# A change to a kernel

A Trainium2 kernel in raw Bass. Each change is traced through the code before it is run; then its result is given, and at the end why.

## The inputs

From the reference program:

~~~python
D_MODEL = 1024
BATCH = 1
SEQ = 256
DEPTH = 2
N_MIXERS = 2
HEAD_DIM = 64
N_HEADS = D_MODEL // HEAD_DIM
N_RWKV = (DEPTH + 1) // 2
N_MOBA = DEPTH // 2
DECAY_LORA = max(32, int(round(1.8 * D_MODEL ** 0.5 / 32)) * 32)
AAA_LORA = max(32, int(round(1.8 * D_MODEL ** 0.5 / 32)) * 32)
GATE_LORA = max(32, int(round(0.6 * D_MODEL ** 0.8 / 32)) * 32)
GN_EPS = HEAD_DIM * 1e-5
MOBA_BLOCK = 256
MOBA_TOPK = 3
Q_CHUNK = 128
ROPE_THETA = 10000.0
D_FF = -(-8 * D_MODEL // (3 * 256)) * 256
ALPHA = (2 * DEPTH) ** 0.25
BETA = (8 * DEPTH) ** -0.25
LN_EPS = 1e-5
DEPTH_2 = 1
N_MEM = 256
D_MIX = D_MODEL
ML_HEADS = 4
ML_DH = D_MIX // 2 // ML_HEADS
ML_W = ML_HEADS * ML_DH
ML_CHUNK = 64
CONV_W = 4
FX_HEADS = 8
FX_DH = (D_MIX - ML_W) // FX_HEADS
FX_W = FX_HEADS * FX_DH
Q_BLOCK = 128
X_HEADS = 4
X_DH = D_MODEL // X_HEADS
D_FF_2 = 4 * D_MODEL
EPS = 1e-6
IN_SIZES = (2 * ML_W, ML_W, ML_W, ML_HEADS, ML_HEADS, FX_W, FX_W, FX_W, FX_HEADS)
def setup_inputs(seed=0):
    out = dict(first_inputs(seed))
    for name, value in second_inputs(seed + 1).items():
        if name != "x":
            out[name + "_2"] = value
    return out
def setup_inputs(seed=0):
    import zlib
    import numpy as np
    out = dict(_drawn_inputs(seed))
    spreads = {}
    factors = {'rwkv_w1': 7.351,
     'rwkv_w2': 7.217,
     'rwkv_a0': 5.047,
     'rwkv_k_k': 7.266,
     'rwkv_k_a': 4.284,
     'rwkv_gn_g': 4.895,
     'rwkv_gn_b': 7.794,
     'ml_conv_b_2': 8.0,
     'ml_b_i_2': 64.0,
     'ml_b_f_2': 31.176,
     'fx_b_f_2': 26.648,
     'ln_x_2': 5.053,
     'ln_mem_2': 3.577}
    for name, (base, spread) in spreads.items():
        noise = np.random.default_rng([zlib.crc32(name.encode()), seed]).standard_normal(out[name].shape)
        drawn = base * np.exp(spread * noise) if base else spread * noise
        out[name] = __import__('jax').numpy.asarray(drawn.astype(out[name].dtype))
    for name, factor in factors.items():
        out[name] = (out[name] * factor).astype(out[name].dtype)
    return out
~~~

## The kernel

This version passes the check below. Parts that the changes do not touch are left out, as marked.

~~~python
from contextlib import ExitStack
import numpy as np
import concourse.bass as bass
from concourse import mybir
F32 = mybir.dt.float32
F32R = mybir.dt.float32r
ALU = mybir.AluOpType
ACT = mybir.ActivationFunctionType
AX_X = mybir.AxisListType.X
P = 128
T = 256
TT = T // P
C = 1024
KT = C // P
HD = 64
NEG = -1.0e30
SLAB = 2048
RAW = 3
WS = 3
# ... lines 20 to 25 left out
GLORA = 160
# ... lines 27 to 104 left out
PARAMS = [("rwkv_mu", 6 * KT), ("rwkv_w0", KT), ("rwkv_a0", KT), ("rwkv_k_k", KT), ("rwkv_k_a", KT),
# ... lines 106 to 108 left out
PCOL = {}
for _name, _n in PARAMS:
    PCOL[_name] = sum(n for _, n in PARAMS[:len(PCOL)])
N_PARAMS = sum(n for _, n in PARAMS)
# ... lines 113 to 119 left out
    at, out = 0, {}
# ... lines 121 to 129 left out
def build(nc, d, out, upto=99):
    plan, first = weight_plan()
    n_slabs = len(plan)
    with ExitStack() as ctx:
        def sb(name, shape, dt=F32, where=None):
            return (where or ctx).enter_context(nc.sbuf_tensor(name, shape, dt))
        def sem(name):
            return ctx.enter_context(nc.semaphore(name))
        ps = ctx.enter_context(nc.psum_tensor("ps", [P, 8, 512], F32))
        w_raw = sb("w_raw", [P, RAW, SLAB])
        w_hi = sb("w_hi", [P, WS, SLAB], F32R)
        w_lo = sb("w_lo", [P, WS, SLAB], F32R)
        x_tm = sb("x_tm", [P, TT, C])
        mix_hi = sb("mix_hi", [P, KT, T], F32R)
        mix_lo = sb("mix_lo", [P, KT, T], F32R)
        cols_b, n_b = const_columns("base")
        base_c = sb("base_c", [P, n_b])
        par = sb("par", [P, N_PARAMS])
# ... lines 148 to 157 left out
        ident = base_c[:, 0:P]
        causal = base_c[:, P:4 * P]
        with ExitStack() as a_rw:
# ... lines 161 to 164 left out
            v_tm = sb("v_tm", [P, TT, C], where=a_rw)
            cols_r, n_r = const_columns("rwkv")
            rw_c = sb("rw_c", [P, n_r], where=a_rw)
            lora_wa = sb("lora_wa", [2 * LORA, T], where=a_rw)
            sw, av, kk = (sb(n, [P, 16, P], where=a_rw) for n in ("sw", "av", "kk"))
            sig_g = sb("sig_g", [P, T], where=a_rw)
            sig_g2 = sb("sig_g2", [GLORA - P, T], where=a_rw)
            with ExitStack() as a:
# ... lines 173 to 179 stand in the diff
            a1 = v_tm[:, 0, KT * LORA:2 * KT * LORA].rearrange("p (k n) -> p k n", k=KT)
            g1 = x_tm[:, :, :].rearrange("p t c -> p (t c)")[:, 0:KT * GLORA].rearrange("p (k n) -> p k n", k=KT)
            with ExitStack() as a:
                dd_m = [sb(f"dd_{n}", [P, TT, 2, 4, HB], where=a) for n in ("a", "b")]
                nt_m, w_m = (sb(n, [P, TT, 4, HB], where=a) for n in ("nt_m", "w_m"))
                off_m = [sb(f"off_{n}", [HB, TT, 4, HB], where=a) for n in ("a", "b")]
                rb = sb("rb", [P, 2, TT, 4, P], where=a)
                akrk_b = sb("akrk_b", [P, TT, 4, 2, P], where=a)
# ... lines 188 to 203 left out
            g_sb, y_sq, y_fm, y_sb = (w_raw[:, 1, 512 * n:512 * n + 512].rearrange("p (a b) -> p a b", a=m)
# ... lines 205 to 211 left out
        def rc(name, lo=0, n=None):
            at, m = cols_r[name]
            return rw_c[:, at + lo:at + (n or m)]
# ... lines 215 to 264 left out
        raw_loaded = [sem(f"raw_loaded{i}") for i in range(RAW)]
        hi_done, lo_done, slab_done = sem("hi_done"), sem("lo_done"), sem("slab_done")
        dve_step, act_step, pool_step = sem("dve_step"), sem("act_step"), sem("pool_step")
        consts_loaded, par_loaded, x_loaded, xt_loaded = (
            sem("consts_loaded"), sem("par_loaded"), sem("x_loaded"), [sem("xt_loaded0"), sem("xt_loaded1")])
        lora1_loaded, lora2_loaded = sem("lora1_loaded"), sem("lora2_loaded")
        out_stored = sem("out_stored")
        eps_set = sem("eps_set")
        def wait_slab(eng, i, r=0, per=0):
            eng.wait_ge(lo_done, i + 1 + r * per)
        def wview(w, i, kind):
            v = w[:, i % WS, :]
# ... lines 277 to 283 stand in the diff
        chain_ready, chain_taken = sem("chain_ready"), sem("chain_taken")
        side_ready, side_act, side_dve = sem("side_ready"), sem("side_act"), sem("side_dve")
        kk2_ready, rkr_ready, cum_ready, exp_done, prep_ready, growth_done, k_scale_ready = (
            sem(n) for n in ("kk2_ready", "rkr_ready", "cum_ready", "exp_done", "prep_ready", "growth_done", "k_scale_ready",))
        inv_ready = [sem(f"inv_ready{t}") for t in range(TT)]
        inv_taken = [sem(f"inv_taken{t}") for t in range(TT)]
        near_taken = [sem(f"near_taken{t}") for t in range(TT)]
        turned_taken = [sem(f"turned_taken{t}") for t in range(TT)]
        yvar_ready, ysd_ready, y_ready, rwkv_lo_done = (
            sem(n) for n in ("yvar_ready", "ysd_ready", "y_ready", "rwkv_lo_done"))
        rate_ready, rate_taken, norm_ready, norm_taken = (
            sem(n) for n in ("rate_ready", "rate_taken", "norm_ready", "norm_taken"))
        bonus_ready, gn_loaded, one_less_set = sem("bonus_ready"), sem("gn_loaded"), sem("one_less_set")
        gate_lora_loaded, kmod_ready, kk_ready, a_ready, ymean_ready, ysq_ready = (
            sem(n) for n in ("gate_lora_loaded", "kmod_ready", "kk_ready", "a_ready", "ymean_ready",
# ... lines 299 to 340 left out
        MIXES = [("r", 0), ("k", 2), ("w", 1), ("a", 4), ("v", 3), ("g", 5)]
        stat_ready, sd_ready, xn_ready, tr_ready, xfm_ready, xhi_ready, xlo_ready, xtm_ready = (
            sem(n) for n in ("stat_ready", "sd_ready", "xn_ready", "tr_ready", "xfm_ready", "xhi_ready",
                             "xlo_ready", "xtm_ready"))
        gain_loaded = sem("gain_loaded")
        ffn_act, ffn_taken, hid_hi_done, hid_ready = (
            sem(n) for n in ("ffn_act", "ffn_taken", "hid_hi_done", "hid_ready"))
        p_taken = sem("p_taken")
        late_loaded = sem("late_loaded")
        rot_ready, rope_done, scores_ready, masked_ready, exp_ready, p_ready, pt_ready, pt_taken = (
            sem(n) for n in ("rot_ready", "rope_done", "scores_ready", "masked_ready", "exp_ready", "p_ready",
                             "pt_ready", "pt_taken"))
        o_ready, o_taken, o_lo_done = sem("o_ready"), sem("o_taken"), sem("o_lo_done")
        conv_ready, silu_ready, gate_mm, gate_abs, gate_ln, gate_rows, gate_tr, gate_cols, em_ready = (
            sem(n) for n in ("conv_ready", "silu_ready", "gate_mm", "gate_abs", "gate_ln", "gate_rows", "gate_tr",
                             "gate_cols", "em_ready"))
        row_ready, row_taken, w_ready, ml_var, ml_sd, ml_ready, ml_tr, ml_fm = (
            sem(n) for n in ("row_ready", "row_taken", "w_ready", "ml_var", "ml_sd", "ml_ready", "ml_tr", "ml_fm"))
        bank_done = sem("bank_done")
        rstd_ready, xn0_ready, xn_act, xn_dve = sem("rstd_ready"), sem("xn0_ready"), sem("xn_act"), sem("xn_dve")
        mem_loaded, final_ready = sem("mem_loaded"), sem("final_ready")
# ... lines 362 to 399 left out
        def pcol(name, n=0):
            return par[:, PCOL[name] + n:PCOL[name] + n + 1]
        def chain(eng, s):
            count = [0]
            def link(ins):
                count[0] += 1
                ins.then_inc(s, 1)
                eng.wait_ge(s, count[0])
# ... lines 408 to 410 left out
        def _(sp):
            def load_g(g):
                at = slice(256 * g, 256 * g + 256)
                for dst, src in ((g2, d["g2"][0:P]), (g2b, d["g2"][P:GLORA])):
                    sp.dma_start(dst[:, :], src[:, at]).then_inc(gate_lora_loaded, 16)
                if g:
                    sp.wait_ge(y_ready, g)
                for dst, src in ((gn_g, d["gn_g"]), (gn_b, d["gn_b"])):
                    sp.dma_start(dst[:, :], src[:, at].partition_broadcast(P)).then_inc(gn_loaded, 16)
# ... lines 420 to 431 stand in the diff
                    sp.wait_ge(mix_lo_done, 4)
                    load_g(0)
            for g in range(1, 4):
                if g == 3:
                    sp.wait_ge(chain_ready, chain_at(2, C_Y1) + 1)
                    sp.dma_start(x_tm[:, :, :], d["x"]).then_inc(x_loaded, 16)
                sp.wait_ge(side_ready, side_at(g - 1, S_G) + 1)
                load_g(g)
                if g == 1:
                    load(17)
            sp.wait_ge(rwkv_lo_done, 3)
            load(16)
            rounds = (n_slabs - 18) // 6
            with sp.Fori(0, rounds) as r:
# ... lines 446 to 449 left out
            for n, (t, at) in enumerate(((0, slice(0, C)), (1, slice(0, 512)), (1, slice(512, C)))):
                sp.wait_ge(final_ready, n + 1)
                sp.dma_start(out[:, t, at], xn[:, t, at]).then_inc(out_stored, 16)
            sp.wait_ge(out_stored, 48)
        @block.scalar
        def _(act):
            link = chain(act, act_step)
            def hi(i, r=0, per=0):
                if i >= n_slabs:
                    return
                act.wait_ge(raw_loaded[i % RAW], 16 * (i // RAW + 1) + r * (16 * per // RAW))
                if i >= WS:
                    act.wait_ge(slab_done, i - WS + 1 + r * per)
                nc.scalar.copy(w_hi[:, i % WS, :], w_raw[:, i % RAW, :]).then_inc(hi_done, 1)
            def take_proj(i):
                act.wait_ge(slab_done, i + 1)
                n, g = i // 4, i % 4
                if n == 2:
                    nc.scalar.copy(v_tm[:, :, 256 * g:256 * g + 256],
                                   ps[:, v_bank(i), :].rearrange("p (a b) -> p a b", a=2)).then_inc(proj_taken, 1)
                else:
                    dst = (r_fm, k_fm)[n]
                    nc.scalar.copy(dst[:, 4 * g:4 * g + 4, :],
                                   ps[:, i % 4, :].rearrange("p (a b) -> p a b", a=4)).then_inc(proj_taken, 1)
                if i < 9:
                    hi(i + WS)
# ... lines 476 to 499 stand in the diff
            def chain_bank(g, k):
                n = chain_at(g, k)
                act.wait_ge(chain_ready, n + 1)
                return ps[:, n % 2, :]
            def side(g, k):
                n = side_at(g, k)
                act.wait_ge(side_ready, n + 1)
                return ps[:, side_bank(n), :]
            def squares(g):
                act.wait_ge(mixed_ready, 7)
                act.wait_ge(proj_taken, 5 + g)
                for m in range(2):
                    at = slice(4 * g + 2 * m, 4 * g + 2 * m + 2)
                    ins = nc.scalar.activation(k_squared[:, at, :], k_fm[:, at, :], ACT.Square,
                                               scale=pcol("rwkv_k_k", 2 * g + m))
                ins.then_inc(kk2_ready, 1)
            def key_scale(g):
# ... lines 517 to 520 left out
                for m in range(2):
                    ins = nc.scalar.activation(kmod[:, 2 * m:2 * m + 2, :], av[:, 4 * g + 2 * m:4 * g + 2 * m + 2, :], ACT.Identity,
                                               scale=pcol("rwkv_k_a", 2 * g + m),
                                               bias=one_less_ka[:, 2 * g + m:2 * g + m + 1])
                ins.then_inc(k_scale_ready, 1)
            def growth(g):
# ... lines 527 to 530 left out
                nc.scalar.activation(mid_plus[:, :], cum[:, :, P // 2 - 1], ACT.Copy, scale=DECAY)
                link(nc.scalar.activation(mid_minus[:, :], cum[:, :, P // 2 - 1], ACT.Copy, scale=-DECAY))
# ... lines 533 to 547 left out
            def hi_half(i, q):
                act.wait_ge(raw_loaded[i % RAW], 16 * (i // RAW + 1))
                act.wait_ge(slab_done, i - WS + 1)
                at = slice(1024 * q, 1024 * q + 1024)
                ins = nc.scalar.copy(w_hi[:, i % WS, at], w_raw[:, i % RAW, at])
                if q:
                    ins.then_inc(hi_done, 1)
            def take_rates(g):
                for q, (name, dst) in enumerate((("rwkv_w0", sw), ("rwkv_a0", av))):
                    act.wait_ge(rate_ready, 2 * g + q + 1)
                    z = ps[:, RATE_BANKS[g][q], :]
                    for m in range(2):
                        ins = nc.scalar.activation(dst[:, 4 * g + 2 * m:4 * g + 2 * m + 2, :], z[:, T * m:T * m + T].rearrange(
                            "p (t c) -> p t c", t=2), ACT.Sigmoid, bias=pcol(name, 2 * g + m))
# ... lines 562 to 566 left out
            def side_step(g, k):
                z = side(g, k)
                if k == S_BON:
                    ins = nc.scalar.copy(bon[:, g, :], z[:, 0:8])
                elif k == S_BK:
                    ins = nc.scalar.copy(bk_tm[:, :, :, :].rearrange("p a b c -> p (a b c)"), z)
                elif k == S_G:
                    if g == 0:
                        act.wait_ge(lo_done, 14)
                    ins = nc.scalar.copy((g_sb if g < 3 else g_last)[:, :, :], z.rearrange("p (a b) -> p a b", a=2))
                else:
# ... lines 578 to 581 left out
                    nc.scalar.copy((y_fm if g < 3 else y_last_fm)[:, :, f], z)
                    ins = nc.scalar.copy(mix_hi[:, 2 * g:2 * g + 2, f], z)
                ins.then_inc(side_act, 1)
            def chain_step(g, k):
                z = chain_bank(g, k)
                low, high = slice(0, HB), slice(HB, P)
                if k in (C_U0, C_U1):
                    ins = nc.scalar.copy(u_m[low, :], z[low, 0:256])
                elif k in (C_V0, C_V1):
                    ins = nc.scalar.copy(u_m[high, :], z[high, 0:256])
                elif k in (C_SA0, C_SA1):
                    ins = nc.scalar.copy(sa_m[low, k == C_SA1, :], z[low, 0:256])
                elif k in (C_SB0, C_SB1):
                    ins = nc.scalar.copy(sa_m[high, k == C_SB1, :], z[high, 0:256])
                elif k == C_ST:
                    for m in range(2):
                        ins = nc.scalar.activation(state[:, m, :], z[:, HD * m:HD * m + HD], ACT.Copy,
                                                   scale=sdec[:, g, m:m + 1])
                else:
                    t = int(k == C_Y1)
                    ins = nc.scalar.copy((y_sb if g < 3 else y_last)[:, 4 * t:4 * t + 4, :], z[:, 0:256].rearrange("p (h c) -> p h c", h=4))
                ins.then_inc(chain_taken, 1)
            def take_near(g):
                n = side_at(g, S_NT)
                act.wait_ge(side_ready, n + 1)
                nc.scalar.copy(nt_m[:, :, :, :].rearrange("p t h c -> p (t h c)"), ps[:, side_bank(n), :]).then_inc(side_act, 1)
            def take_turned(g, slot, t):
                act.wait_ge(inv_taken[t], SLOTS * g + slot + 1)
                nc.scalar.copy(by_bank(dd_m[g % 2][:, t, 1]), level_banks(t, 1)).then_inc(turned_taken[t], 1)
# ... lines 611 to 618 left out
            act.wait_ge(lora1_mm, 2)
# ... lines 620 to 625 left out
            take_proj(5)
            decay(0)
            squares(1)
            take_proj(6)
            squares(2)
            take_norm(1)
            take_proj(7)
            take_norm(2)
            squares(3)
            take_proj(8)
            take_norm(3)
            take_near(0)
            take_proj(9)
            for g in range(4):
                for slot in range(SLOTS):
# ... lines 641 to 650 left out
                    if g < 3:
                        if slot == 0:
                            key_scale(g + 1)
                        elif slot == 1:
                            growth(g + 1)
                        elif slot == 3:
                            decay(g + 1)
                        elif slot == NEAR_SLOT:
                            take_near(g + 1)
                    if (g, slot) == (0, 7):
                        take_proj(10)
                    elif (g, slot) == (0, 9):
                        take_proj(11)
# ... lines 664 to 666 left out
            for k in LAST_CHAIN:
                chain_step(3, k)
                if k == C_ST:
                    hi(first["rwkv_o"] + WS)
                elif k == C_U1:
                    last_deviation(0)
                elif k == C_SA1:
                    side_step(3, S_G)
                elif k == C_V1:
                    side_step(2, S_YT)
            side_step(3, S_YT)
            hi(first["rwkv_o"] + 1 + WS)
            last_deviation(1)
            side_step(3, S_YU)
            def after(i, r=0, per=0):
                hi(i + WS, r, per)
# ... lines 683 to 702 left out
            def normalized(q, t, src):
# ... lines 704 to 708 left out
                else:
                    ins = nc.scalar.activation(xn[:, t, at], src[:, t, at], ACT.Copy, scale=rstd[:, t:t + 1])
                ins.then_inc(xn_act if t else xn0_ready, 1)
            def to_features(q, k):
                name, g_at, b_at, e, mean = NORMS[q]
                act.wait_ge(tr_ready, KT * FM_NORMS.index(q) + 2 * (k // 2) + 2)
                if q not in BY_PARTS and q != 5:
                    return nc.scalar.activation(x_hi[:, k, :], feature_tile(q, k), ACT.Copy, scale=pcol(g_at[0], g_at[1] + k))
                if b_at:
                    return nc.scalar.activation(x_fm[:, k, :], feature_tile(q, k), ACT.Identity,
                                                scale=pcol(g_at[0], g_at[1] + k), bias=pcol(b_at[0], b_at[1] + k))
                return nc.scalar.activation(x_fm[:, k, :], feature_tile(q, k), ACT.Copy, scale=pcol(g_at[0], g_at[1] + k))
            def high_part(k, n):
                nc.scalar.copy(x_hi[:, k:k + n, :], x_fm[:, k:k + n, :]).then_inc(xhi_ready, n)
# ... lines 723 to 775 left out
            def ffn(name):
                s0, n, h0, per, rounds = FFN[name]
                slabs = per * (2 if name == "ff2" else 3)
                def step(j, r=0):
                    up, down = ffn_slabs(name, j)
                    if j < n:
# ... lines 782 to 793 left out
                        nc.scalar.copy(hid_hi[:, j % 2, :], hid[:, j % 2, :]).then_inc(hid_hi_done, 1)
# ... lines 795 to 807 left out
            def take(n, i, dst, scale=1.0):
                act.wait_ge(slab_done, i + 1)
                nc.scalar.activation(dst, ps[:, n % 3, :].rearrange("p (a b) -> p a b", a=2), ACT.Copy,
# ... lines 811 to 819 left out
            def take_pt(u, dst, n):
                act.wait_ge(pt_ready, u + 1)
                nc.scalar.copy(dst[:, u % 4, 0:n], ps[:, 4 + u % 4, 0:n]).then_inc(pt_taken, 1)
            def take_o(o, bank, o_sb, f2, ready=None):
# ... lines 824 to 826 left out
                z = ps[:, bank, :].rearrange("p (a b) -> p a b", a=2)
                nc.scalar.copy(o_sb[:, :, :], z)
                nc.scalar.copy(mix_hi[:, f2, :], z).then_inc(o_taken, 1)
            load_gain("mix", 0, 0)
# ... lines 831 to 867 left out
            load_gain("mix", 1, 2)
# ... lines 869 to 889 left out
            nc.scalar.copy(tc[:, :, :], ps[:, 3, 0:P].rearrange("p (a b) -> p a b", a=2)).then_inc(gate_cols, 1)
# ... lines 891 to 907 left out
            def take_memory(n):
# ... lines 909 to 912 left out
                nc.scalar.copy(dst, z).then_inc(p_taken, 1)
# ... lines 914 to 934 left out
            for b in range(2):
                act.wait_ge(ml_fm, b + 1)
                nc.scalar.copy(mix_hi[:, 2 * b:2 * b + 2, :], se_o[:, :, :]).then_inc(o_taken, 1)
# ... lines 938 to 965 left out
        def _(pool):
# ... lines 967 to 979 left out
            def outputs(g):
# ... lines 981 to 983 left out
                plink(tt(y_sb[:, :, :], y_sb[:, :, :], along(ymean[:, :], HD), ALU.subtract))
                tt(y_sq[:, :, :], y_sb[:, :, :], y_sb[:, :, :], ALU.mult).then_inc(ysq_ready, 1)
                pool.wait_ge(yvar_ready, g + 1)
                plink(nc.gpsimd.tensor_scalar(yrs[:, :], yvar[:, :], 1.0 / HD, GN_EPS, ALU.mult, ALU.add))
# ... lines 988 to 995 left out
                plink(tt(flat(y_sb), flat(y_sb), over(gn_b[:, :], TT), ALU.add))
                plink(tt(flat(y_sb), flat(y_sb), flat(y_sq), ALU.add))
# ... lines 998 to 1015 left out
            plink(tt(offset, offset, over(gn_b[:, :], TT), ALU.add))
# ... lines 1017 to 1019 left out
            def gain_offset(q, t, n):
                at = slice(512 * n, 512 * n + 512)
                plink(nc.gpsimd.tensor_tensor(x_tm[:, t, at], xn[:, t, at], gain[:, 0, at], ALU.mult))
                ins = nc.gpsimd.tensor_tensor(x_tm[:, t, at], x_tm[:, t, at], gain[:, 1, at], ALU.add)
# ... lines 1024 to 1036 left out
        def _(dve):
            link = chain(dve, dve_step)
            V = nc.vector
            for n, e in enumerate((LN_EPS, GN_EPS, RMS_EPS)):
                ins = V.memset(eps_c[:, n:n + 1], e)
            link(ins)
            def lo(i, r=0, per=0):
                if i >= n_slabs:
                    return
                dve.wait_ge(hi_done, i + 1 + r * per)
# ... lines 1047 to 1083 stand in the diff
            mix(5)
            lo(7)
            dve.wait_ge(slab_done, 4)
            mix_low(2, 4, mix_lo, mix_hi)
            dve.wait_ge(consts_loaded, 32)
            dve.wait_ge(par_loaded, 16)
            V.tensor_scalar(one_less_ka[:, :], par[:, PCOL["rwkv_k_a"]:PCOL["rwkv_k_a"] + KT], -1.0, 1.0, ALU.mult, ALU.add)\
             .then_inc(one_less_set, 1)
            for k in range(KT):
                ins = V.tensor_scalar(rk_sel[:, k, :], rc("headsel"), pcol("rwkv_r_k", k), None, ALU.mult)
            link(ins)
            flat = lambda t: t.rearrange("p a b -> p (a b)")
            def decays(g):
# ... lines 1097 to 1100 left out
                else:
                    dve.wait_ge(mix_lo_done, 4)
                V.tensor_tensor_scan(flat(cum), rc("reset"), flat(sw[:, k4, :]), 0.0, ALU.mult, ALU.add).then_inc(cum_ready, 1)
# ... lines 1104 to 1106 left out
            def normalized_k(g, m):
# ... lines 1108 to 1111 left out
                V.scalar_tensor_tensor(kk[:, at, :], k_fm[:, at, :], pcol("rwkv_k_k", 2 * g + m), norm_k[:, at, :],
# ... lines 1113 to 1121 left out
            def y_mean(g):
                dve.wait_ge(chain_taken, chain_at(g, C_Y1) + 1)
                link(V.tensor_reduce(ymean[:, :], y_sb[:, :, :], AX_X, ALU.add))
                V.tensor_scalar(ymean[:, :], ymean[:, :], 1.0 / HD, None, ALU.mult).then_inc(ymean_ready, 1)
            def y_variance(g):
                dve.wait_ge(ysq_ready, g + 1)
                V.tensor_reduce(yvar[:, :], y_sq[:, :, :], AX_X, ALU.add).then_inc(yvar_ready, 1)
            def mix_out_low(g, k=S_YT):
                wait_side(dve, side_at(g, k))
                f = slice(0, T) if g < 3 else tok(int(k == S_YU))
                V.tensor_tensor(mix_lo[:, 2 * g:2 * g + 2, f], (y_fm if g < 3 else y_last_fm)[:, :, f], mix_hi[:, 2 * g:2 * g + 2, f].bitcast(F32),
                                ALU.subtract).then_inc(rwkv_lo_done, 1)
            def last_statistics(t):
# ... lines 1135 to 1137 left out
                link(V.tensor_reduce(mean, y, AX_X, ALU.add))
                link(V.scalar_tensor_tensor(y, along(mean, HD), -1.0 / HD, y, ALU.mult, ALU.add))
                link(V.tensor_tensor(y2, y, y, ALU.mult))
                V.tensor_reduce(last_var[:, at], y2, AX_X, ALU.add).then_inc(yvar_ready, 1)
            def last_outputs(t):
# ... lines 1143 to 1150 left out
                V.tensor_tensor(flat2, flat2, e_pos[:, 2 * t:2 * t + 2, :].rearrange("p a c -> p (a c)"), ALU.add)\
                 .then_inc(y_ready, 1)
            def take_scores(g):
# ... lines 1154 to 1159 left out
                for t in range(TT):
                    four = dd[:, t, 0, :, :]
                    V.tensor_tensor(four, four, over(rc("ident_h"), 4), ALU.add).then_inc(near_taken[t], 1)
# ... lines 1163 to 1176 left out
            def take_half_level(g, slot):
                n, dd = slot // 2 + 1, dd_m[g % 2]
                for t in range(TT):
# ... lines 1180 to 1183 left out
                    else:
                        d = by_bank(dd[:, t, 0])
                        V.tensor_tensor(d, level_banks(t, 0), d, ALU.add).then_inc(inv_taken[t], 1)
            def lo_quarter(i, q):
                at = slice(512 * q, 512 * q + 512)
                dve.wait_ge(hi_done, i + 1)
                ins = V.tensor_tensor(w_lo[:, i % WS, at], w_raw[:, i % RAW, at], w_hi[:, i % WS, at].bitcast(F32), ALU.subtract)
                if q == 3:
                    ins.then_inc(lo_done, 1)
# ... lines 1193 to 1196 left out
            lo(8)
            a_tilde(0)
            lo(9)
            for m in range(2):
                normalized_k(1, m)
            lo(10)
# ... lines 1203 to 1205 left out
            for g in range(4):
                for slot in range(SLOTS):
# ... lines 1208 to 1214 left out
                    elif (g, slot) == (1, 6):
# ... lines 1216 to 1221 left out
                    if g < 3:
                        if slot == 0:
                            decays(g + 1)
                        elif slot == 1:
                            modified_k(g + 1)
                        elif slot == 4:
                            a_tilde(g + 1)
                    if g:
                        if slot == 6:
                            y_mean(g - 1)
                        elif slot == 8:
                            y_variance(g - 1)
            lo(first["rwkv_o"] + WS)
# ... lines 1235 to 1240 left out
            lo(first["rwkv_o"] + 1 + WS)
            mix_out_low(3, S_YU)
            def after(i, r=0, per=0):
                lo(i + WS, r, per)
            def add_product(src, scale, t, n, last_slab, product, base=0):
# ... lines 1246 to 1250 left out
                return V.scalar_tensor_tensor(at, at, scale, ps[:, base + 2 * t + n, :], ALU.mult, ALU.add)
# ... lines 1252 to 1263 left out
            def normalized(q, t, at, src):
                dve.wait_ge(rstd_ready, 2 * q + t + 1)
                if NORMS[q][4]:
                    ins = V.tensor_scalar(xn[:, t, at], src[:, t, at], mv[:, t, 0:1], rstd[:, t:t + 1],
                                          ALU.subtract, ALU.mult)
# ... lines 1269 to 1271 left out
            def to_features(q, k):
                name, g_at, b_at, e, mean = NORMS[q]
                dve.wait_ge(tr_ready, KT * FM_NORMS.index(q) + 2 * (k // 2) + 2)
                if b_at:
                    return V.tensor_scalar(x_fm[:, k, :], feature_tile(q, k), pcol(g_at[0], g_at[1] + k),
                                           pcol(b_at[0], b_at[1] + k), ALU.mult, ALU.add)
                return V.tensor_scalar(x_fm[:, k, :], feature_tile(q, k), pcol(g_at[0], g_at[1] + k), None, ALU.mult)
            def low_part(q, k, n, ready):
                dve.wait_ge(xhi_ready, KT * FM_NORMS.index(q) + ready)
                V.tensor_tensor(x_lo[:, k:k + n, :], x_fm[:, k:k + n, :], x_hi[:, k:k + n, :].bitcast(F32), ALU.subtract)\
                 .then_inc(xlo_ready, n)
            def features(q):
                if q not in BY_PARTS:
                    g_at = NORMS[q][1]
                    for k in range(KT):
                        dve.wait_ge(xhi_ready, KT * FM_NORMS.index(q) + 2 * (k // 2) + 2)
                        V.scalar_tensor_tensor(x_lo[:, k, :], feature_tile(q, k), pcol(g_at[0], g_at[1] + k),
                                               x_hi[:, k, :].bitcast(F32), ALU.mult, ALU.subtract).then_inc(xlo_ready, 1)
# ... lines 1290 to 1325 left out
            def last_of_first_model(scale, last_slab, product):
                def centred(t, at):
                    return V.scalar_tensor_tensor(x_tm[:, t, at], x_tm[:, t, at], mv[:, t, 0:1], gain[:, 0, at],
                                                  ALU.subtract, ALU.mult)
                def scaled(t, at):
                    dve.wait_ge(rstd_ready, 6 + t + 1)
                    V.scalar_tensor_tensor(x_tm[:, t, at], x_tm[:, t, at], rstd[:, t:t + 1], gain[:, 1, at],
                                           ALU.mult, ALU.add).then_inc(stat_ready, 1)
# ... lines 1334 to 1365 left out
            def ffn(name):
                s0, n, h0, per, rounds = FFN[name]
                slabs = per * (2 if name == "ff2" else 3)
                def step(j, r=0):
                    up, down = ffn_slabs(name, j)
                    if j < n:
# ... lines 1372 to 1389 left out
                        V.tensor_tensor(hid_lo[:, j % 2, :], hid[:, j % 2, :], hid_hi[:, j % 2, :].bitcast(F32),
                                        ALU.subtract).then_inc(hid_ready, 1)
# ... lines 1392 to 1403 left out
            def masked(u, s, tiles, mask):
                dve.wait_ge(scores_ready, u + 1)
                for t, c0, c1 in tiles:
                    n = 2 * (u % 4) + t
                    ins = V.tensor_tensor_reduce(out=s[:, u % 4, c0:c1], in0=ps[:, 4 + u % 4, c0:c1], in1=mask(u, t, c0, c1),
                                                 scale=1.0, scalar=-3.0e38, op0=ALU.add, op1=ALU.max,
# ... lines 1410 to 1420 left out
            def out_low(o, o_sb, f2):
                dve.wait_ge(o_taken, o + 1)
                V.tensor_tensor(mix_lo[:, f2, :], o_sb[:, :, :], mix_hi[:, f2, :].bitcast(F32),
                                ALU.subtract).then_inc(o_lo_done, 1)
# ... lines 1425 to 1437 left out
            def rope(g, n):
# ... lines 1439 to 1444 left out
                V.tensor_tensor(dst[:, :, :], dst[:, :, :], rt[:, :, :], ALU.add).then_inc(rope_done, 1)
# ... lines 1446 to 1483 left out
            link(V.tensor_scalar(zf[:, :], ps[0:12, 3, 0:T], gate_bf[:, :], None, ALU.add))
            link(V.tensor_scalar(gi[0:4, :], ps[0:4, 3, T:2 * T], gate_bi[:, :], None, ALU.add))
# ... lines 1486 to 1488 left out
            link(V.tensor_tensor(zf[:, :], zf[:, :], za[:, :], ALU.subtract))
            link(V.tensor_tensor_scan(gst[0:12, :], ones_t[:, :], zf[:, :], 0.0, ALU.mult, ALU.add))
            link(V.tensor_tensor(gi[0:4, :], gi[0:4, :], gst[0:4, :], ALU.subtract))
# ... lines 1492 to 1500 left out
            for k in range(KT):
                ins = V.tensor_scalar(conv_out[:, k, :], conv_in[:, k, 0:T], pcol("ml_conv_w_2", k), pcol("ml_conv_b_2", k),
                                      ALU.mult, ALU.add)
            link(ins)
            for n in range(1, 4):
# ... lines 1506 to 1508 left out
                for k in range(KT):
                    ins = V.scalar_tensor_tensor(conv_out[:, k, :], conv_in[:, k, n:n + T], pcol("ml_conv_w_2", KT * n + k),
                                                 conv_out[:, k, :], ALU.mult, ALU.add)
# ... lines 1512 to 1519 left out
            for t in range(TT):
                ins = V.tensor_tensor(em[:, 4 * t:4 * t + 4], tc[:, t, 0:4], tc[:, t, 32:36], ALU.add)
            ins.then_inc(em_ready, 1)
            def rows(u, n):
                dve.wait_ge(row_ready, n + 1)
                for t, c0, c1 in CAUSAL:
                    z = ps[:, 3, 0:c1 - c0]
                    dst = bias[:, u, c0:c1]
                    if n < 4:
                        ins = V.scalar_tensor_tensor(dst, z, tc[:, t, 32 + n:33 + n], causal[:, c0:c1], ALU.subtract, ALU.add)
                    else:
                        link(V.tensor_scalar(dst, z, -1.0, tc[:, t, n:n + 1], ALU.mult, ALU.add))
                        ins = V.tensor_tensor(dst, dst, causal[:, c0:c1], ALU.add)
# ... lines 1533 to 1553 left out
            for u in range(4):
                dve.wait_ge(scores_ready, U_ML + u + 1)
                dve.wait_ge(w_ready, u + 1)
                for t, c0, c1 in CAUSAL:
                    ins = V.tensor_tensor_reduce(out=se_s[:, u, c0:c1], in0=ps[:, 4 + u, c0:c1], in1=bias[:, u, c0:c1],
                                                 scale=1.0, scalar=0.0, op0=ALU.mult, op1=ALU.add,
# ... lines 1560 to 1580 left out
            V.tensor_reduce(ml_rs[:, :], ml_sq, AX_X, ALU.add).then_inc(ml_var, 1)
# ... lines 1582 to 1591 left out
            for b in range(2):
                dve.wait_ge(ml_tr, b + 1)
                dve.wait_ge(o_lo_done, O_FX + 1 + b)
                for m in range(2):
                    ins = V.tensor_scalar(se_o[:, m, :], ps[:, b, T * m:T * m + T], pcol("ml_norm_2", 2 * b + m), None, ALU.mult)
# ... lines 1597 to 1628 left out
        def _(pe):
            def three(out, hi_l, lo_l, hi_r, lo_r, start, stop):
                nc.tensor.matmul(out, hi_l, hi_r, start=start, stop=False)
                nc.tensor.matmul(out, hi_l, lo_r, start=False, stop=False)
                return nc.tensor.matmul(out, lo_l, hi_r, start=False, stop=stop)
            def wide_fm(i, hi_x, lo_x, bank, r=0, per=0):
                wait_slab(pe, i, r, per)
                wh, wl = wview(w_hi, i, "wide"), wview(w_lo, i, "wide")
                for m in range(2):
                    for k in range(KT):
                        f = slice(P * m, P * m + P)
# ... lines 1640 to 1649 stand in the diff
                        last = three(ps[:, bank, T * m:T * m + T], wh[:, k, f], wl[:, k, f], hi_x[:, k, :], lo_x[:, k, :],
                                     n == 0 and m == 0, n == KT - 1 and m == 1)
                last.then_inc(slab_done, 1)
            def wide_tm(i, hi_x, lo_x, bank):
                wait_slab(pe, i)
                wh, wl = wview(w_hi, i, "wide"), wview(w_lo, i, "wide")
                for t in range(TT):
                    for k in range(KT):
                        f = slice(P * t, P * t + P)
                        last = three(ps[:, bank, T * t:T * t + T], hi_x[:, k, f], lo_x[:, k, f], wh[:, k, :], wl[:, k, :],
                                     k == 0, k == KT - 1)
                last.then_inc(slab_done, 1)
            def tall_unit(i, hi_x, lo_x, start, stop, t, n, base=0):
                wh, wl = wview(w_hi, i, "tall"), wview(w_lo, i, "tall")
                for k in range(2):
                    f, c = slice(P * t, P * t + P), slice(512 * n, 512 * n + 512)
                    last = three(ps[:, base + 2 * t + n, :], hi_x[:, k, f], lo_x[:, k, f], wh[:, k, c], wl[:, k, c],
# ... lines 1667 to 1669 left out
                elif stop:
                    last.then_inc(bank_done, 1)
            def tall(i, hi_x, lo_x, start, r=0, per=0):
                wait_slab(pe, i, r, per)
                for t in range(TT):
                    for n in range(2):
                        tall_unit(i, hi_x, lo_x, start, False, t, n)
            mm = nc.tensor.matmul
            fence = chain(pe, pe_step)
            for i in range(4):
# ... lines 1680 to 1688 stand in the diff
            last.then_inc(lora1_mm, 1)
            def chain_bank(g, k):
                n = chain_at(g, k)
                if n >= 2:
                    pe.wait_ge(chain_taken, n - 1)
                return ps[:, n % 2, :]
            def free_side(n):
                if n >= 2:
# ... lines 1697 to 1702 left out
            def side_step(g, k):
# ... lines 1704 to 1712 left out
                elif k == S_BK:
# ... lines 1714 to 1717 left out
                elif k == S_G:
# ... lines 1719 to 1722 left out
                elif k in PAIRS:
# ... lines 1724 to 1782 left out
            def chain_step(g, k):
# ... lines 1784 to 1797 left out
                elif k in (C_SA0, C_SA1, C_SB0, C_SB1):
                    half = halves_of(int(k in (C_SB0, C_SB1)))
                    pe.wait_ge(chain_taken, chain_at(g, k))
                    pe.wait_ge(inv_taken[t], SLOTS * (g + 1))
                    for s, h in enumerate(HEADS):
                        last = mm(z[half, HD * h:HD * h + HD], dd[half, t, 0, s, :], u_m[half, HD * h:HD * h + HD],
                                  start=True, stop=True)
                elif k in (C_V0, C_V1):
# ... lines 1806 to 1809 left out
                elif k == C_ST:
# ... lines 1811 to 1830 left out
            pe.wait_ge(mix_lo_done, 3)
            for i in range(4, 8):
                pe.wait_ge(proj_taken, i - 3)
                if i == 6:
                    pe.wait_ge(rate_taken, 8)
                wide_fm(i, rx_hi, rx_lo, i % 4)
                if i == 4:
                    pe.wait_ge(lora1_out, 1)
                    pe.wait_ge(lora2_loaded, 32)
                    pe.wait_ge(consts_loaded, 32)
                    decay_and_rate(0)
                    pe.wait_ge(proj_taken, 4)
                    decay_and_rate(1)
# ... lines 1844 to 1849 stand in the diff
                                      start=k == 0, stop=k == KT - 1)
                    last.then_inc(lora1_mm, 1)
                    pe.wait_ge(rate_taken, 2)
                    key_norm(0)
                    pe.wait_ge(rate_taken, 4)
                    decay_and_rate(3)
                elif i == 7:
                    key_norm(1)
                    key_norm(2)
            pe.wait_ge(mix_lo_done, 4)
            pe.wait_ge(proj_taken, 7)
            wide_tm(8, mix_hi, mix_lo, v_bank(8))
# ... lines 1862 to 1866 left out
            wide_tm(9, mix_hi, mix_lo, v_bank(9))
            pe.wait_ge(norm_taken, 4)
            pe.wait_ge(proj_taken, 10)
            def v_part(n):
# ... lines 1871 to 1873 left out
                wh, wl = wview(w_hi, i, "wide"), wview(w_lo, i, "wide")
                last = three(ps[:, v_bank(i), T * t:T * t + T], mix_hi[:, k, tok(t)], mix_lo[:, k, tok(t)], wh[:, k, :], wl[:, k, :],
# ... lines 1876 to 1917 left out
            def out_unit(i, t, n):
                wait_slab(pe, first["rwkv_o"] + i)
                wh, wl = wview(w_hi, first["rwkv_o"] + i, "tall"), wview(w_lo, first["rwkv_o"] + i, "tall")
                f, c = tok(t), slice(512 * n, 512 * n + 512)
                for k in range(2):
                    last = three(ps[:, 2 + 2 * t + n, :], mix_hi[:, 2 * i + k, f], mix_lo[:, 2 * i + k, f], wh[:, k, c], wl[:, k, c],
# ... lines 1924 to 1926 left out
                elif i == 3:
# ... lines 1928 to 1979 left out
            def product(section, count):
                pe.wait_ge(o_taken, count)
                part = lambda i: (mix_hi[:, 2 * i:2 * i + 2, :], mix_lo[:, 2 * i:2 * i + 2, :])
# ... lines 1983 to 1988 left out
            def ffn(name, q):
                s0, n, h0, per, rounds = FFN[name]
                slabs = per * (2 if name == "ff2" else 3)
                def step(j, r=0):
                    up, down = ffn_slabs(name, j)
                    if j < n:
                        if h0 + j >= 2:
                            pe.wait_ge(ffn_taken, h0 + j - 1 + r * per)
                        for m, i in enumerate(up):
                            if j == 0 and m == 0:
                                wide_as_ready(i, x_hi, x_lo, 4, k_order(q), xlo_ready)
# ... lines 2000 to 2017 left out
            def project(n, i, wide, order=None):
                if n >= 3:
                    pe.wait_ge(p_taken, max(n - 2, P_FIRST["x_q"]) if n >= P_FIRST["x_q"] else n - 2)
                if order:
                    wide_as_ready(i, x_hi, x_lo, n % 3, order, xlo_ready)
# ... lines 2023 to 2059 left out
            def moba_outputs(g):
                bank = 3 if g < 3 else 4
                if g < 3:
                    pe.wait_ge(rope_done, 2 * g + 4)
                for s, h in enumerate(HEADS):
# ... lines 2065 to 2067 left out
                    mm(ps[q, bank, T * m:T * m + T], v(0), ma_p[:, s, 0:T], start=True, stop=False)
                    last = mm(ps[q, bank, T * m + P:T * m + T], v(1), ma_p[:, s, T:T + P], start=False, stop=True)
                last.then_inc(o_ready, 1)
            def moba_unit(i, t, n):
                tall_unit(first["moba_o"] + i, mix_hi[:, 2 * i:2 * i + 2, :], mix_lo[:, 2 * i:2 * i + 2, :], i == 0, i == 3, t, n)
# ... lines 2073 to 2132 left out
            def memory_product(n):
                pe.wait_ge(p_taken, MEMORY_TAKEN[n])
                if n == 0:
                    wide_as_ready(memory_slab(0), x_hi, x_lo, MEMORY_BANK[0],
# ... lines 2137 to 2226 left out
            def mixed_unit(i, t, n):
                tall_unit(first["mix_o"] + i, mix_hi[:, 2 * i:2 * i + 2, :], mix_lo[:, 2 * i:2 * i + 2, :], i == 0, i == 3, t, n)
# ... lines 2229 to 2298 left out
    for which, names in CONST_SETS.items():
# ... lines 2300 to 2312 left out
~~~

## The check

Each version is built for the chip and then run in the instruction-level simulator with its race detector on. The run must end, and the outputs must be finite and agree with the reference within bounds. A version can fail by a data race, a semaphore race, a deadlock, NaN or inf, wrong values, a read of memory that it has not written, or a refusal by the build. The simulator fills memory that was never written with NaN and refuses most reads of bytes that still belong to an earlier tile. The race detector takes semaphore waits and drains, with what follows from them, as order. Queue order serves between TensorE's matmuls and transposes, except in the row-tile case below; on another engine it does not order a compute instruction's write after an earlier compute instruction's read, whatever the distance. It also counts as data races, when nothing orders them, two engines on one PSUM bank and 32-partition quadrant, reads included; two matmuls from different row tiles of one tiling mode into one bank and quadrant; and two Pool instructions in which different Q7 cores both read or both write the same 16 partitions, the cores being counted from each operand's start partition. A wait on an engine's compute instruction covers its earlier compute instructions. Most reads of SBUF or PSUM bytes last written under another tensor's name are refused, padding included.

## Change 1, to the kernel above

~~~diff
--- before.py
+++ after.py
@@ -173,7 +173,7 @@
                 rx_hi = sb("rx_hi", [P, KT, T], F32R, a)
                 rx_lo = sb("rx_lo", [P, KT, T], F32R, a)
                 xt = sb("xt", [P, KT, T], where=a)
-                xx = sb("xx", [P, KT, T], where=a)
+                less_mu = sb("less_mu", [P, KT * T], where=a)
                 mixed = sb("mixed", [P, 2, KT, T], where=a)
             wa2 = v_tm[:, 1, :]
             w1 = v_tm[:, 0, 0:KT * LORA].rearrange("p (k n) -> p k n", k=KT)
@@ -277,7 +277,8 @@
             return v.rearrange("p (k n) -> p k n", k=8 if kind == "wide" else 2)
         pe_step = sem("pe_step")
         HEADS = [0, 2, 1, 3]
-        mixed_ready = sem("mixed_ready")
+        mixed_ready, scaled_ready, mu_ready = sem("mixed_ready"), sem("scaled_ready"), sem("mu_ready")
+        first_raw, first_hi, first_lo = sem("first_raw"), sem("first_hi"), sem("first_lo")
         mix_hi_done, mix_lo_done = sem("mix_hi_done"), sem("mix_lo_done")
         lora1_mm, lora1_out = sem("lora1_mm"), sem("lora1_out")
         proj_taken = sem("proj_taken")
@@ -420,12 +421,14 @@
             sp.dma_start(par[:, :], d["params"]).then_inc(par_loaded, 16)
             for n, k in enumerate((slice(0, KT // 2), slice(KT // 2, KT))):
                 sp.dma_start(xt[:, k, :], d["xT"][:, k]).then_inc(xt_loaded[n], 16)
+                at = slice(SLAB // 2 * n, SLAB // 2 * n + SLAB // 2)
+                sp.dma_start(w_raw[:, 0, at], d["weights"][0][:, at]).then_inc(raw_loaded[0] if n else first_raw, 16)
             def load(i, r=0, per=0):
                 if i >= RAW:
                     wait_slab(sp, i - RAW, r, per)
                 src = d["weights"][i + r * per] if per else d["weights"][i]
                 sp.dma_start(w_raw[:, i % RAW, :], src).then_inc(raw_loaded[i % RAW], 16)
-            for i in range(16):
+            for i in range(1, 16):
                 load(i)
                 if i == 11:
                     sp.wait_ge(lora1_mm, 2)
@@ -476,24 +479,47 @@
             def mix_high(q, dst, k=slice(0, KT)):
                 act.wait_ge(mixed_ready, q + 1 + (k.stop == KT))
                 nc.scalar.copy(dst[:, k, :], mixed[:, q % 2, k, :]).then_inc(mix_hi_done, 1)
-            mix_high(0, mix_hi, slice(0, KT // 2))
-            hi(0)
-            mix_high(0, mix_hi, slice(KT // 2, KT))
+            def scale(q, ks=slice(0, KT)):
+                if q in (2, 3):
+                    act.wait_ge(mix_hi_done, q)
+                    act.wait_ge(mix_lo_done, q)
+                elif q in (4, 5):
+                    act.wait_ge(lora1_mm, 1)
+                for k in range(ks.start, ks.stop):
+                    at = KT * MIXES[q][1] + k
+                    nc.scalar.activation(mixed[:, q % 2, k, :], xt[:, k, :], ACT.Copy,
+                                         scale=less_mu[:, at:at + 1]).then_inc(scaled_ready, 1)
+            halves = (slice(0, KT // 2), slice(KT // 2, KT))
+            act.wait_ge(mu_ready, 1)
+            for n in range(2):
+                act.wait_ge(xt_loaded[n], 16)
+                scale(0, halves[n])
+                at = slice(SLAB // 2 * n, SLAB // 2 * n + SLAB // 2)
+                act.wait_ge(raw_loaded[0] if n else first_raw, 16)
+                nc.scalar.copy(w_hi[:, 0, at], w_raw[:, 0, at]).then_inc(hi_done if n else first_hi, 1)
+                mix_high(0, mix_hi, halves[n])
+            hi(1)
+            hi(2)
+            scale(1)
+            take_proj(0)
+            mix_high(1, rx_hi)
             nc.scalar.dma_start(w1[:, :, :], d["w1"]).then_inc(lora1_loaded, 16)
             nc.scalar.dma_start(a1[:, :, :], d["a1"]).then_inc(lora1_loaded, 16)
+            scale(2)
+            scale(3)
+            take_proj(1)
+            take_proj(2)
             nc.scalar.dma_start(g1[:, :, :], d["g1"]).then_inc(lora1_loaded, 16)
             for n, w in enumerate(("w2", "a2")):
                 nc.scalar.dma_start(wa2[LORA * n:LORA * n + LORA, :], d[w]).then_inc(lora2_loaded, 16)
-            nc.scalar.dma_start(base_c[:, :], d["const_base"]).then_inc(consts_loaded, 16)
-            nc.scalar.dma_start(rw_c[:, :], d["const_rwkv"]).then_inc(consts_loaded, 16)
-            hi(1)
-            hi(2)
-            mix_high(1, rx_hi)
-            for i in range(4):
-                take_proj(i)
+            take_proj(3)
             act.wait_ge(lora1_mm, 1)
             nc.scalar.activation(lora_wa[0:LORA, :], ps[0:LORA, 4, 0:T], ACT.Tanh)
             nc.scalar.copy(lora_wa[LORA:2 * LORA, :], ps[LORA:2 * LORA, 4, 0:T]).then_inc(lora1_out, 1)
+            scale(4)
+            nc.scalar.dma_start(base_c[:, :], d["const_base"]).then_inc(consts_loaded, 16)
+            nc.scalar.dma_start(rw_c[:, :], d["const_rwkv"]).then_inc(consts_loaded, 16)
+            scale(5)
             take_proj(4)
             act.wait_ge(slab_done, 4)
             mix_high(4, mix_hi)
@@ -1047,37 +1073,35 @@
                 V.tensor_tensor(w_lo[:, i % WS, :], w_raw[:, i % RAW, :], w_hi[:, i % WS, :].bitcast(F32),
                                 ALU.subtract).then_inc(lo_done, 1)
             def mix(q, ks=slice(0, KT)):
-                if q in (2, 3):
-                    dve.wait_ge(mix_hi_done, q)
-                    dve.wait_ge(mix_lo_done, q)
-                elif q in (4, 5):
-                    dve.wait_ge(lora1_mm, 1)
                 for k in range(ks.start, ks.stop):
-                    ins = V.scalar_tensor_tensor(mixed[:, q % 2, k, :], xx[:, k, :], pcol("rwkv_mu", KT * MIXES[q][1] + k),
-                                                 xt[:, k, :], ALU.mult, ALU.add)
+                    dve.wait_ge(scaled_ready, KT * q + k + 1)
+                    ins = V.scalar_tensor_tensor(mixed[:, q % 2, k, 1:T], xt[:, k, 0:T - 1],
+                                                 pcol("rwkv_mu", KT * MIXES[q][1] + k), mixed[:, q % 2, k, 1:T],
+                                                 ALU.mult, ALU.add)
                 ins.then_inc(mixed_ready, 1)
             def mix_low(n, q, dst, high, k=slice(0, KT)):
                 dve.wait_ge(mix_hi_done, n + 1 + (k.stop == KT))
                 V.tensor_tensor(dst[:, k, :], mixed[:, q % 2, k, :], high[:, k, :].bitcast(F32),
                                 ALU.subtract).then_inc(mix_lo_done, 1)
             dve.wait_ge(par_loaded, 16)
+            V.tensor_scalar(less_mu[:, 0:6 * KT], par[:, PCOL["rwkv_mu"]:PCOL["rwkv_mu"] + 6 * KT], -1.0, 1.0, ALU.mult, ALU.add)\
+             .then_inc(mu_ready, 1)
             halves = (slice(0, KT // 2), slice(KT // 2, KT))
             for n, k in enumerate(halves):
-                dve.wait_ge(xt_loaded[n], 16)
-                V.tensor_tensor(xx[:, k, 1:T], xt[:, k, 0:T - 1], xt[:, k, 1:T], ALU.subtract)
-                link(V.tensor_scalar(xx[:, k, 0:1], xt[:, k, 0:1], -1.0, None, ALU.mult))
                 mix(0, k)
-            mix_low(0, 0, mix_lo, mix_hi, halves[0])
-            lo(0)
-            mix_low(0, 0, mix_lo, mix_hi, halves[1])
+                at = slice(SLAB // 2 * n, SLAB // 2 * n + SLAB // 2)
+                dve.wait_ge(hi_done if n else first_hi, 1)
+                V.tensor_tensor(w_lo[:, 0, at], w_raw[:, 0, at], w_hi[:, 0, at].bitcast(F32), ALU.subtract)\
+                 .then_inc(lo_done if n else first_lo, 1)
+                mix_low(0, 0, mix_lo, mix_hi, k)
             lo(1)
+            lo(2)
             mix(1)
-            lo(2)
+            lo(3)
             mix_low(1, 1, rx_lo, rx_hi)
             mix(2)
-            lo(3)
+            mix(3)
             lo(4)
-            mix(3)
             lo(5)
             lo(6)
             mix(4)
@@ -1640,10 +1664,15 @@
                         last = three(ps[:, bank, T * m:T * m + T], wh[:, k, f], wl[:, k, f], hi_x[:, k, :], lo_x[:, k, :],
                                      k == 0, k == KT - 1)
                 last.then_inc(slab_done, 1)
-            def wide_as_ready(i, hi_x, lo_x, bank, order, x_ready):
-                wait_slab(pe, i)
+            def wide_as_ready(i, hi_x, lo_x, bank, order, x_ready, half=None):
+                if half:
+                    pe.wait_ge(half, 1)
+                else:
+                    wait_slab(pe, i)
                 wh, wl = wview(w_hi, i, "wide"), wview(w_lo, i, "wide")
                 for n, (k, count) in enumerate(order):
+                    if half and n == KT // 2:
+                        wait_slab(pe, i)
                     pe.wait_ge(x_ready, count)
                     for m in range(2):
                         f = slice(P * m, P * m + P)
@@ -1680,9 +1709,10 @@
                 if i:
                     wide_fm(i, mix_hi, mix_lo, i % 4)
                 else:
-                    wide_as_ready(i, mix_hi, mix_lo, 0, [(k, k // 4 + 1) for k in range(KT)], mix_lo_done)
+                    wide_as_ready(i, mix_hi, mix_lo, 0, [(k, k // 4 + 1) for k in range(KT)], mix_lo_done,
+                                  half=first_lo)
             pe.wait_ge(mixed_ready, 5)
-            pe.wait_ge(lora1_loaded, 48)
+            pe.wait_ge(lora1_loaded, 32)
             for k in range(KT):
                 for n, w in enumerate((w1, a1)):
                     last = mm(ps[LORA * n:LORA * n + LORA, 4, 0:T], w[:, k, :], mixed[:, n, k, :], start=k == 0, stop=k == KT - 1)
@@ -1844,6 +1874,7 @@
                     pe.wait_ge(proj_taken, 5)
                     decay_and_rate(2)
                     pe.wait_ge(mixed_ready, 7)
+                    pe.wait_ge(lora1_loaded, 48)
                     for lo_c, hi_c, at in ((0, P, 0), (P, GLORA, T)):
                         for k in range(KT):
                             last = mm(ps[0:hi_c - lo_c, 5, at:at + T], g1[:, k, lo_c:hi_c], mixed[:, 1, k, :],
~~~

### Trace

1. The hunks, in diff order.
   - Allocation: `xx` [P, KT, T] is replaced by `less_mu` [P, KT*T], the same 8192 bytes per partition.
   - Semaphores: `scaled_ready`, `mu_ready`, `first_raw`, `first_hi` and `first_lo` are added.
   - SP: slab 0 is loaded in two halves, on `first_raw` and `raw_loaded[0]`. The load loop starts at 1.
   - ScalarE: `scale(q)` writes `mixed`. Slab 0's high part is split, and `take_proj`, the `mix_high` calls and the constant and LoRA DMAs are reordered.
   - VectorE: `mix` becomes an in-place multiply-add over columns 1:T, `less_mu` is computed, and slab 0's low part is split.
   - TensorE: `wide_as_ready` takes `half`. The first `lora1_loaded` wait drops from 48 to 32, and a wait for 48 is added before the `g1` matmuls.

2. `less_mu`: is every byte read also written? VectorE writes columns 0:48 as 1 - mu after `par_loaded` 16, and increments `mu_ready`. ScalarE waits for `mu_ready` 1 and reads column `KT * MIXES[q][1] + k`, at most 8*5+7 = 47. All reads lie inside 0:48, and no printed line still reads `xx`. The scale operand is [P,1] fp32 in SBUF, which is legal for an ACTIVATE.

3. Arithmetic: the old value was xt[t] + mu*(xt[t-1] - xt[t]), and at t=0 it was xt[0]*(1-mu). The new code scales the whole row by 1-mu, then adds mu*xt[t-1] on columns 1:T. Column 0 keeps (1-mu)*xt[0]. The values agree up to rounding.

4. Slab 0 halves: the first half posts 16 on `first_raw`, the second posts 16 on `raw_loaded[0]`, so each semaphore has one DMA. Slab 3 waits `raw_loaded[0]` for 32, and its load is issued after `lo_done` 1, which follows `hi_done` 1 and therefore the second half's landing. The first half is covered as well, because VectorE's second low half comes after its first, which waited on `first_hi`. That closes reuse of raw slot 0.
   TensorE reads k 0..3 after `first_lo` 1; with k stride 256 those are columns 0:1024, exactly the first half. At n=4 it calls `wait_slab(pe, 0)`, `lo_done` 1, before columns 1024:2048.

5. `mixed` slots. q=0 uses slot 0 and q=1 uses slot 1, both fresh.
   - `scale(2)` rewrites slot 0 after `mix_hi_done` 2 and `mix_lo_done` 2, which are the two halves of q=0.
   - `scale(3)` rewrites slot 1 after 3 and 3, which are q=1.
   - `scale(4)` and `scale(5)` follow `lora1_mm` 1, the matmuls that read both slots. Those matmuls waited `mixed_ready` 5, so VectorE's writes for q=2 and q=3 were complete.
   - VectorE waits `scaled_ready` 8q+k+1: 1 at q=0 k=0, 17 at q=2 k=0, 48 at q=5 k=7. ScalarE posts one increment per k in that same q order, 48 in all, so the waits match. `xt` is covered through these, because ScalarE waited `xt_loaded[n]` before each half. At k=4 only `xt[:, 4]` itself is read, so no cross-half read occurs.

6. Is there a cycle between ScalarE and VectorE?
   - ScalarE: halves of q=0, `hi(1)`, `hi(2)`, `scale(1)`, `take_proj(0)` (`slab_done` 1, then `hi(3)`), `mix_high(1)` (`mixed_ready` 3), `scale(2)`, `scale(3)`, `take_proj(1)`.
   - VectorE: halves of q=0, `lo(1)`, `lo(2)`, `mix(1)`, `lo(3)` (`hi_done` 4), `mix_low(1)` (`mix_hi_done` 3), `mix(2)`, `mix(3)`, `lo(4)`.
   - TensorE finishes slab 0 from `mix_lo_done` 2 and `lo_done` 1, which lets `hi(3)` run, then `lo(3)`. `mix_high(1)` needs only `mix(1)`, and `scale(3)` needs `mix_low(1)`, which precedes `lo(4)`. `take_proj(1)` then gives `hi(4)`, `take_proj(2)` gives `hi(5)` and `take_proj(3)` gives `hi(6)`. `lo(4)` to `lo(6)` follow. Then `scale(4)` after `lora1_mm` 1 releases `mix(4)`. The order can progress.

7. Constants: `base_c` and `rw_c` are now issued after `scale(4)`. TensorE waits `consts_loaded` 32 after slab 4, and VectorE waits 32 after `mix_low(2, 4, ...)`. Issuing them needs `lora1_mm` 1, which TensorE reaches before slab 4. Nothing in that chain needs the constants, so there is no cycle. Both waits take the full total of two DMAs.

8. `lora1_loaded` receives three DMAs from the ScalarE queue: `w1` (+16), `a1` (+16), then after `scale(2)`, `scale(3)`, `take_proj(1)`, `take_proj(2)` the `g1` load (+16). TensorE now does `pe.wait_ge(lora1_loaded, 32)`. Can `g1`'s increments help meet 32? That is impossible only if `w1` and `a1` are known complete before `g1` is issued.
   The waits on ScalarE between them are `mix_hi_done` 2 and 3, `mix_lo_done` 2 and 3, `slab_done` 2 and `slab_done` 3. These come from `mixed` and slabs 0 to 2, and none depends on `w1` or `a1`. The only printed waits on `lora1_loaded` are TensorE's, at 32 and 48, and TensorE reaches the first after slab 3's matmuls. It does not gate the issue of `g1`.

9. Does queue order close this? The Trainium skill, in "DMA: Bandwidth & Descriptors", says completion is not FIFO per issuing engine, and that two DMAs in flight sharing a semaphore can let a later one's early engine completions fill the count. For example, `w1` 16, `a1` 10 and `g1` 6 give 32 while part of `a1` is missing. The old wait for 48 took the sum of all three and had no such ambiguity. The later wait for 48 is again the full sum, but it comes after the w1/a1 matmuls. The wait at 32 is thus one that different increments can meet, and the read of `a1` or `w1` in `v_tm` is not truly ordered after its write.

10. Remaining places. `lora2_loaded` gets two DMAs and is awaited at 32, the full sum. `w2`/`a2` write `v_tm[:, 1, :]`, disjoint from w1/a1 in row 0. `proj_taken` keeps order 0, 1, 2, 3, 4. PSUM bank 4 for the LoRA product is read after `lora1_mm` 1, as before. These hold on the printed lines.

11. Ranking: the halves, the slots, the arithmetic and the order of waits close. The one fault found is the partial wait of 32 on a semaphore with three unordered DMAs. The possible overlap exists whatever the timing, because no edge separates `g1`'s issue from the completion of `w1` and `a1`. A detector that works on ordering should report it as a semaphore race at that wait. The same missing edge could be named a data race on `v_tm`, but the ambiguous wait is met first.

Verdict before the run: it fails with a semaphore race (chance of passing: 8 in 100).

### Result

The version failed with a semaphore race.

~~~text
SemaphoreRace: PE (I-4199) waits for semaphore $114 lora1_loaded >= 32, which can be met by Activation (I-228) (incremented it to 16), Activation (I-229) (incremented it to 32) and also by Activation (I-229) (incremented it to 32), Activation (I-260) (incremented it to 48): on hardware the wait may pass after either.
~~~

## Trying a fix

Steps 8 and 9 found this: Activation I-228, I-229 and I-260 are the `w1`, `a1` and `g1` loads, and TensorE's 32 on `lora1_loaded` can count increments from `g1`. ScalarE must wait for 32 before it issues `g1`, which needs no further semaphore.

~~~diff
--- before.py
+++ after.py
@@ -510,4 +510,5 @@
             take_proj(1)
             take_proj(2)
+            act.wait_ge(lora1_loaded, 32)
             nc.scalar.dma_start(g1[:, :, :], d["g1"]).then_inc(lora1_loaded, 16)
             for n, w in enumerate(("w2", "a2")):
~~~

Only `w1` and `a1` can supply the first 32, so the increments of `g1` come after those TensorE's wait counts. Both loads are issued earlier without waiting for `g1`, so no cycle arises, and the later wait for 48 still takes all three. The buffers and the semaphore total stay the same. The remaining risk is a second fault, likely in left-out lines that reuse the memory of `xt`, `mixed` or `less_mu`, which ScalarE now also accesses. Chance of passing: 86 in 100.

The patched version passed the check.

The pass confirms that making `g1` follow the full 32 ends the ambiguity, in the check only: the patched version was not run on a chip. The fault is cured with more order than needed: "must wait" is too strong, since a semaphore for `g1` alone would also do. The overlap of `g1` with `w1` and `a1` is given up, and later ScalarE work waits too. `mixed` is not newly accessed by ScalarE: `mix_high` already read it, and only the writes of `scale` are new.

## Why change 1 failed

The deciding rule is in the message, and the Trainium skill's "DMA: Bandwidth & Descriptors" supports it: DMAs in flight on one semaphore can fill each other's count. Before the change the wait was 48, the sum of all three loads, which no subset can reach.

By that page a chip is exposed too: the matmuls could read stale `w1` or `a1` bytes. How often that would happen was not measured.

The trace in hindsight. Steps 8 and 9 decided it. Step 8's list is short: "The waits on ScalarE between them are `mix_hi_done` 2 and 3, `mix_lo_done` 2 and 3, `slab_done` 2 and `slab_done` 3." The calls `hi(4)` and `hi(5)` inside `take_proj(1)` and `take_proj(2)` also wait `raw_loaded[1]` and `raw_loaded[2]` for 32. Those belong to slabs 4 and 5, so "These come from `mixed` and slabs 0 to 2" is incomplete too; neither depends on `w1` or `a1`, and the conclusion stands.

The patched version keeps the split slab 0, the `mixed` handover, the arithmetic and the late constants, which settles those doubts for the check.

To carry over. When a wait takes a partial count of a semaphore that several DMAs increment, check that the DMAs outside the intended subset cannot be issued before that subset has fully landed, or give them a semaphore of their own; issue order on one queue does not show it.
